# A change to a kernel

A Trainium2 kernel in raw Bass. Each change is traced through the code before it is run; then its result is given, and at the end why.

## The inputs

From the reference program:

~~~python
D_MODEL = 1024
BATCH = 1
SEQ = 256
DEPTH = 2
N_A_LAYERS = DEPTH // 2
N_B_LAYERS = DEPTH - N_A_LAYERS
N_DENSE = (DEPTH + 1) // 2
N_MOE = DEPTH // 2
DN_HEADS = 8
DN_DK = 128
DN_DV = 128
DN_CONV = 4
DN_CHUNK = 64
SW_Q_HEADS = 16
SW_KV_HEADS = 4
SW_HEAD_DIM = 64
SW_WINDOW = 128
SW_BLOCK = 128
D_FF = 2816
N_EXPERTS = 8
TOP_K = 2
D_EXPERT = 2816
DEEP_ALPHA = (2 * DEPTH) ** 0.25
DEEP_BETA = (8 * DEPTH) ** -0.25
LN_EPS = 1e-5
RMS_EPS = 1e-6
kernel_name = "yoco_deltanet_swa_sink_alibi_moe_deepnorm"
_drawn_inputs = setup_inputs
def setup_inputs(seed: int = 0) -> dict:
    key = jax.random.key(seed)
    ks = jax.random.split(key, 20)
    f32 = jnp.float32
    D = D_MODEL
    def nrm(k, shape, scale):
        return jax.random.normal(k, shape, f32) * scale
    dn_in_width = 2 * DN_HEADS * DN_DK + 2 * DN_HEADS * DN_DV + 2 * DN_HEADS
    dt = jnp.exp(jax.random.uniform(ks[3], (N_A_LAYERS, DN_HEADS), f32,
                                    math_log(1e-3), math_log(1e-1)))
    dt_bias = dt + jnp.log(-jnp.expm1(-dt))
    n_kv = SW_KV_HEADS * SW_HEAD_DIM
    w_k = nrm(ks[7], (D, n_kv), D ** -0.5)
    w_v = nrm(ks[8], (D, n_kv), D ** -0.5 * DEEP_BETA)
    return {
        "x": jax.random.normal(ks[0], (BATCH, SEQ, D), f32),
        "dn_w_in": nrm(ks[1], (N_A_LAYERS, D, dn_in_width), D ** -0.5),
        "dn_conv_w": nrm(ks[2], (N_A_LAYERS, DN_CONV, 2 * DN_HEADS * DN_DK + DN_HEADS * DN_DV), DN_CONV ** -0.5),
        "dn_a_log": jnp.log(jax.random.uniform(ks[4], (N_A_LAYERS, DN_HEADS), f32, 1.0, 16.0)),
        "dn_dt_bias": dt_bias,
        "dn_norm_w": 1.0 + nrm(ks[5], (N_A_LAYERS, DN_DV), 0.02),
        "dn_w_out": nrm(ks[6], (N_A_LAYERS, DN_HEADS * DN_DV, D), (DN_HEADS * DN_DV) ** -0.5 * DEEP_BETA),
        "w_kv_shared": jnp.concatenate([w_k, w_v], axis=1),
        "sw_w_q": nrm(ks[9], (N_B_LAYERS, D, SW_Q_HEADS * SW_HEAD_DIM), D ** -0.5),
        "sw_sinks": nrm(ks[10], (N_B_LAYERS, SW_Q_HEADS), 1.0),
        "sw_w_out": nrm(ks[11], (N_B_LAYERS, SW_Q_HEADS * SW_HEAD_DIM, D), (SW_Q_HEADS * SW_HEAD_DIM) ** -0.5 * DEEP_BETA),
        "ffn_w_gu": nrm(ks[12], (N_DENSE, D, 2 * D_FF), D ** -0.5),
        "ffn_w_down": nrm(ks[13], (N_DENSE, D_FF, D), D_FF ** -0.5 * DEEP_BETA),
        "moe_w_router": nrm(ks[14], (N_MOE, D, N_EXPERTS), D ** -0.5),
        "moe_w_gu": nrm(ks[15], (N_MOE, N_EXPERTS, D, 2 * D_EXPERT), D ** -0.5),
        "moe_w_down": nrm(ks[16], (N_MOE, N_EXPERTS, D_EXPERT, D), D_EXPERT ** -0.5 * DEEP_BETA),
        "ln_g": 1.0 + nrm(ks[17], (DEPTH, 2, D), 0.02),
        "ln_b": nrm(ks[18], (DEPTH, 2, D), 0.02),
    }
def setup_inputs(seed=0):
    import zlib
    import numpy as np
    out = dict(_drawn_inputs(seed))
    spreads = {}
    factors = {'dn_norm_w': 8.0, 'sw_sinks': 4.658}
    for name, (base, spread) in spreads.items():
        noise = np.random.default_rng([zlib.crc32(name.encode()), seed]).standard_normal(out[name].shape)
        drawn = base * np.exp(spread * noise) if base else spread * noise
        out[name] = __import__('jax').numpy.asarray(drawn.astype(out[name].dtype))
    for name, factor in factors.items():
        out[name] = (out[name] * factor).astype(out[name].dtype)
    return out
~~~

## The kernel

This version passes the check below. Parts that the changes do not touch are left out, as marked.

~~~python
from contextlib import ExitStack
import concourse.bass as bass
from concourse import mybir
ALU = mybir.AluOpType
ACT = mybir.ActivationFunctionType
AX = mybir.AxisListType
F32 = mybir.dt.float32
F32R = mybir.dt.float32r
U32 = mybir.dt.uint32
I32 = mybir.dt.int32
P = 128
BIG = 1.0e30
# ... lines 13 to 15 left out
AHEAD = 3
def trunk(nc, x_in, w_in, conv_w, a_log, dt_bias, norm_w, w_out, w_kv, w_q, sinks, w_o, w_gu, w_down,
          w_router, moe_gu, moe_down, ln_g, ln_b, out):
    _, T, D = x_in.shape
    NB = T // P
    KD = D // P
    H = a_log.shape[1]
    DK = P
    TAPS = conv_w.shape[1]
    QKV = conv_w.shape[2] // P
# ... lines 26 to 28 left out
    HD = w_kv.shape[1] // (2 * HKV)
    FF = w_down.shape[1]
    FC = FF // 256
    E = w_router.shape[2]
    ALPHA = float(4 ** 0.25)
# ... lines 34 to 40 left out
    U_Q = U_KV + 2
    U_O = U_Q + 4
    U_MOE = U_O + 4
    CHUNKS = FF // 512 + 1
    GU_E = 4 * (CHUNKS - 1) + 2
# ... lines 46 to 52 left out
    with ctx:
        def sb(name, shape, dt=F32, where=None):
            return (where or ctx).enter_context(nc.sbuf_tensor(name, shape, dt))
        def sem(name):
            return ctx.enter_context(nc.semaphore(name))
# ... lines 58 to 63 left out
        ident = sb("ident", [P, P])
        ones = sb("ones", [P, P])
        tri_incl = sb("tri_incl", [P, P])
# ... lines 67 to 71 left out
        ps = ctx.enter_context(nc.psum_tensor("ps", [P, 8, 512], F32))
# ... lines 73 to 113 left out
        with ExitStack() as a:
# ... lines 115 to 121 left out
            oT_lo = sb("oT_lo", [P, KD, T], F32R, where=a)
# ... lines 123 to 128 left out
        xg = sb("xg", [P, D])
        xg_hi = sb("xg_hi", [P, KD, P], F32R)
        xg_lo = sb("xg_lo", [P, KD, P], F32R)
        sgE = sb("sgE", [P, 2, 512])
        actE = sb("actE", [P, 2, 512])
        hE_hi = sb("hE_hi", [P, 2 * FC, P], F32R)
# ... lines 135 to 165 stand in the diff
        hi_ready, lo_ready, unit_used = sem("hi_ready"), sem("lo_ready"), sem("unit_used")
        x_here, small_here, bcast_here = sem("x_here"), sem("small_here"), sem("bcast_here")
        ln_here, sink_here = sem("ln_here"), sem("sink_here")
        consts = sem("consts")
        turned, turn_hi, turn_lo = sem("turned"), sem("turn_hi"), sem("turn_lo")
        ln_var, ln_rstd, ln_done = sem("ln_var"), sem("ln_rstd"), [sem(f"ln_done{b}") for b in range(NB)]
        conv_step, tap_ready, silu_done = sem("conv_step"), sem("tap_ready"), sem("silu_done")
        z_done, cw_turned, cw_here = sem("z_done"), sem("cw_turned"), sem("cw_here")
        ab_cut, ab_mm, ab_here = sem("ab_cut"), sem("ab_mm"), sem("ab_here")
        g_act, g_dve, g_pe = sem("g_act"), sem("g_dve"), sem("g_pe")
        block0_done, x_scaled = sem("block0_done"), sem("x_scaled")
        q_turned, q_squared, k_squared, ss_here, rk_here = (
            sem(n) for n in ("q_turned", "q_squared", "k_squared", "ss_here", "rk_here"))
        kv_turned, kv_taken = sem("kv_turned"), sem("kv_taken")
        gdiff, gmin, decay_here, dmul = sem("gdiff"), sem("gmin"), sem("decay_here"), sem("dmul")
        kback, kback_taken = sem("kback"), sem("kback_taken")
        kk_mm, kk_taken, kq_taken, kq_decayed = (sem(n) for n in ("kk_mm", "kk_taken", "kq_taken", "kq_decayed"))
        kscaled, qg_here = sem("kscaled"), sem("qg_here")
        inv_id, inv_p, inv_pc, inv_r, inv_rc = (sem(f"inv_{n}") for n in ("id", "p", "pc", "r", "rc"))
        scan_mm, scan_ev = sem("scan_mm"), sem("scan_ev")
        o_mm, o_sq, o_ms, o_rms, o_done = (sem(f"o_{n}") for n in ("mm", "sq", "ms", "rms", "done"))
        zn_done = sem("zn_done")
        ffn_silu, ffn_act, ffn_hi, ffn_lo = sem("ffn_silu"), sem("ffn_act"), sem("ffn_hi"), sem("ffn_lo")
        kB_act, kB_dve, vB_here, qB_here = sem("kB_act"), sem("kB_dve"), sem("vB_here"), sem("qB_here")
# ... lines 190 to 200 stand in the diff
        y_out, y_there, y_free = sem("y_out"), sem("y_there"), sem("y_free")
        picked_here = [sem(f"picked_here{b}") for b in range(NB)]
        out_done = sem("out_done")
        dve_chain, act_chain, pool_chain = sem("dve_chain"), sem("act_chain"), sem("pool_chain")
# ... lines 205 to 207 left out
        z_v = w_in[0][:, QKV * P:QKV * P + D].rearrange("(a k p) (c n) -> a c p k n", p=P, k=4, n=512)
        out_v = w_out[0].rearrange("(u k p) n -> u p k n", p=P, k=2)
        gu_v = columns(w_gu[0], 0, 2 * FF, 256)
        down_v = w_down[0].rearrange("(u k p) n -> u p k n", p=P, k=2)
        kv_v = columns(w_kv, 0, 2 * HKV * HD, 256)
# ... lines 213 to 221 stand in the diff
        def slot(buf, j):
            return buf[:, j % (RAW if buf is raw else CUT), :]
        def xT_part(buf, s):
            return buf[:, 4 * (s % 2):4 * (s % 2) + 4, (s // 2) * P:(s // 2) * P + P]
        @block.sync
        def _(sp_):
            def load(j, it, src, view, **dims):
# ... lines 229 to 274 left out
            sp_.wait_ge(route_here, 1)
# ... lines 276 to 278 left out
            for b in range(NB):
                sp_.wait_ge(ln_done[b], 4)
# ... lines 281 to 283 left out
        def _(pool):
            n = [0]
            def link(ins):
                n[0] += 1
                ins.then_inc(pool_chain, 1)
            def settle():
                pool.wait_ge(pool_chain, n[0])
            def select(t, op, fill, base, pattern, mult):
                settle()
                link(pool.affine_select(out=t, in_=t, compare_op=op, fill=fill, base=base,
                                        pattern=pattern, channel_multiplier=mult))
# ... lines 295 to 325 left out
            pool.sem_inc(consts, 1)
# ... lines 327 to 334 left out
            for gr in range(4):
                s = slice(4 * gr, 4 * gr + 4)
                pool.tensor_tensor(Nm[:, s, :], Nm[:, s, :],
                                   nbeta[:, gr // 2, 4 * (gr % 2):4 * (gr % 2) + 4].unsqueeze(2).to_broadcast([P, 4, P]),
                                   ALU.mult).then_inc(dmul, 1)
# ... lines 340 to 342 left out
            for c, s in ((0, egl), (1, eg)):
                pool.tensor_tensor(kt[:, c, :, :], kt[:, c, :, :],
                                   s[:, :].unsqueeze(2).to_broadcast([P, H, P]), ALU.mult).then_inc(kscaled, 1)
            for gr in range(4):
                s = slice(4 * gr, 4 * gr + 4)
                pool.wait_ge(kq_taken, gr + 1)
                pool.tensor_tensor(DT[:, s, :], DT[:, s, :], Tm[:, s, :], ALU.mult).then_inc(kq_decayed, 1)
            pool.wait_ge(g_act, 7)
            pool.wait_ge(kk_mm, 4)
            pool.tensor_tensor(conv[:, 0:H, P:T], conv[:, 0:H, P:T], eG[:, :, :], ALU.mult).then_inc(qg_here, 1)
            pool.wait_ge(z_done, 4)
            pool.wait_ge(bcast_here, 48)
            for b in range(NB):
                v = zn[:, b, :].rearrange("p (h d) -> p h d", h=H)
                pool.tensor_tensor(v, v, nw[:, :].unsqueeze(1).to_broadcast([P, H, P]), ALU.mult).then_inc(zn_done, 1)
# ... lines 358 to 360 left out
            def norm(i):
                for b in range(NB):
                    pool.wait_ge(ln_var, 2 * i + b + 1)
                    rsqrt(lnrs[:, b:b + 1], lnve[:, b:b + 1]).then_inc(ln_rstd, 1)
                if i < 3:
                    pool.wait_ge(ln_done[0], i + 1)
# ... lines 367 to 384 stand in the diff
            norm(1)
            link(pool.memset(kT2[64:128, :, 0, :], 0.0))
            link(pool.memset(kT2[0:64, :, 1, :], 0.0))
            settle()
            pool.dma_start(sk[:, :], sinks[0].partition_broadcast(P)).then_inc(sink_here, 16)
            for c, (base, op) in enumerate(((0, ALU.is_ge), (P, ALU.is_gt), (0, ALU.is_ge))):
                d = dist[:, c * P:(c + 1) * P]
                link(pool.iota(d, [[-1, P]], base=base, channel_multiplier=1, allow_small_or_imprecise_dtypes=True))
                if c == 1:
                    select(d, ALU.is_gt, BIG, 0, [[1, P]], -1)
                else:
                    select(d, ALU.is_ge, BIG, 0, [[-1, P]], 1)
# ... lines 397 to 414 stand in the diff
                for s in range(E * p + E - 1, E * p + E + 1):
                    pool.wait_ge(y_there, 16 * s)
                    pool.sem_inc(y_free, 1)
            pool.sem_inc(y_free, 1)
            gathers(0)
            pool.wait_ge(route_here, 1)
# ... lines 421 to 427 stand in the diff
                                            bass.IndirectOffsetOnAxis(ap=row[:, i, b, :], axis=0)
                                            ).then_inc(picked_here[b], 16)
            norm(3)
# ... lines 431 to 439 left out
        def _(act):
# ... lines 441 to 447 left out
            def copy(dst, src, scale=1.0):
                return act.activation(dst, src, ACT.Copy, scale=scale)
            def turn(i):
                for s in range(4):
                    act.wait_ge(turned, 4 * i + s + 1)
                    copy(xT_part(xT_hi, s), ps[:, 4 + s, :].rearrange("p (k t) -> p k t", k=4)).then_inc(turn_hi, 1)
            act.dma_start(wab[:, :, :], w_in[0][:, QKV * P + D:].rearrange("(k p) n -> p k n", p=P)).then_inc(wab_here, 16)
            act.dma_start(cw_rows[:, :], conv_w[0].rearrange("a (c p) -> (a c) p", p=P)).then_inc(small_here, 16)
            act.wait_ge(wab_here, 16)
            copy(wab_hi[:, :, :], wab[:, :, :]).then_inc(ab_cut, 1)
# ... lines 458 to 460 left out
            copy(cw[:, :], ps[:, 0, 0:TAPS * QKV]).then_inc(cw_here, 1)
# ... lines 462 to 464 left out
            def project(u):
                used(U_QKV + u)
                for m in range(2):
                    t = 2 * u + m
                    act.activation(conv[:, t, :], ps[:, t % 4, 0:T], ACT.Copy,
                                   scale=cw[:, (TAPS - 1) * QKV + t:(TAPS - 1) * QKV + t + 1]).then_inc(tap_ready, 1)
# ... lines 471 to 484 left out
            act.activation(sp[0][:, :, :], ab[:, :, 0:H], ACT.Exp, scale=-1.0).then_inc(g_act, 1)
# ... lines 486 to 541 left out
            def take(first, end):
                for i, (dst, bank) in list(enumerate(scan_moves()))[first:end]:
                    act.wait_ge(scan_mm, i + 1)
                    act.activation(dst, ps[:, bank, :].rearrange("p (h c) -> p h c", h=4), ACT.Copy,
                                   scale=-1.0 if i in (2, 3) else 1.0).then_inc(scan_ev, 1)
# ... lines 547 to 580 left out
            for m in range(2):
                copy(kT2[0:64, 2 * m, 0, :], ps[0:64, m, 0:T]).then_inc(kB_act, 1)
                copy(kT2[64:128, 2 * m, 1, :], ps[0:64, m, 0:T]).then_inc(kB_act, 1)
            cut_hi(U_KV + 1 + AHEAD)
            def queries(u):
                used(U_Q + u)
                for m in range(2):
                    copy(qT[:, 2 * u + m, :], ps[:, Q_BANK[u % 2], m * T:(m + 1) * T],
                         scale=float(HD) ** -0.5).then_inc(qB_here, 1)
            def exps(gi):
# ... lines 591 to 597 left out
                act.activation(ske[:, st, :, :], ske[:, st, :, :], ACT.Exp).then_inc(sc_exp, 1)
            def turn_probs(gi):
                for r in range(3):
                    n_ = 3 * gi + r
                    act.wait_ge(pt_mm, n_ + 1)
                    copy(pT[:, 4 * r:4 * r + 4, :], ps[:, 4 + n_ % 2, :].rearrange("p (h q) -> p h q", h=4)).then_inc(pt_taken, 1)
            def attended(gi):
                act.wait_ge(pv_mm, gi + 1)
                copy(oT_hi[:, 2 * gi:2 * gi + 2, :], ps[:, 6, :].rearrange("p (k t) -> p k t", k=2)).then_inc(pv_hi, 1)
# ... lines 607 to 622 left out
            exps(3)
            attended(2)
            cut_hi(U_O + 0 + AHEAD)
            turn_probs(3)
# ... lines 627 to 640 stand in the diff
                    for i in range(2):
                        act.wait_ge(xg_turned, 2 * s + i + 1)
                        copy(xg_hi[:, 4 * i:4 * i + 4, :], ps[:, 6 + i, :].rearrange("p (k s) -> p k s", k=4)).then_inc(xg_hi_here, 1)
                def round_h(s, c):
                    act.wait_ge(ff_turned, CHUNKS * s + c + 1)
                    n_ = 4 if c < CHUNKS - 1 else 2
                    copy(hE_hi[:, 4 * c:4 * c + n_, :], ps[:, 6 + c % 2, 0:n_ * P].rearrange("p (m s) -> p m s", m=n_)).then_inc(h_hi, 1)
                def turn_of(it, last):
                    for b in range(2):
                        s = E * p + b + 2 * it
                        for l in range(PER_E):
# ... lines 652 to 657 stand in the diff
                                    used(j, it)
                                    act.activation(sgE[:, c % 2, 0:256], ps[:, 2 * (c % 2), 0:256], ACT.Silu).then_inc(silu_here, 1)
                                elif c < CHUNKS - 1 and t == 0 and a == 1:
                                    used(j, it)
# ... lines 662 to 664 left out
                            elif l == GU_E:
                                round_h(s, CHUNKS - 2)
                            elif l == GU_E + 2:
                                round_h(s, CHUNKS - 1)
                            elif l == GU_E + 5:
                                if not (last and b == 1):
                                    round_xg(s + 1)
                            elif l == PER_E - 1:
                                act.wait_ge(y_free, s + 1)
                                used(j, it)
                                copy(ysb[:, :], ps[:, 4:6, :].rearrange("p b n -> p (b n)")).then_inc(y_out, 1)
                                act.wait_ge(y_out, s + 2)
                                act.dma_start(ys_v[p][b + 2 * it], ysb[:, :]).then_inc(y_there, 16)
                if p:
                    for l in range(AHEAD):
# ... lines 680 to 687 stand in the diff
            experts(0)
            act.wait_ge(route_here, 1)
            full = act.value_load(cint[0:1, 0:1], min_val=0, max_val=T)
            with act.If(full > P):
                experts(1)
        @block.vector
        def _(dve):
            n = [0]
            def link(ins):
                n[0] += 1
                ins.then_inc(dve_chain, 1)
            def settle():
                dve.wait_ge(dve_chain, n[0])
            def step(ins):
                link(ins)
                settle()
            def cut_lo(j, it=0):
                dve.wait_ge(hi_ready, j + 1 + PER_IT * it)
                dve.tensor_tensor(slot(lo, j), slot(raw, j), slot(hi, j).bitcast(F32), ALU.subtract).then_inc(lo_ready, 1)
            def used(j, it=0):
                dve.wait_ge(unit_used, j + 1 + PER_IT * it)
            def turn(i):
                for s in range(4):
                    dve.wait_ge(turn_hi, 4 * i + s + 1)
                    dve.tensor_tensor(xT_part(xT_lo, s), ps[:, 4 + s, :].rearrange("p (k t) -> p k t", k=4),
                                      xT_part(xT_hi, s).bitcast(F32), ALU.subtract).then_inc(turn_lo, 1)
            def norm(i, bank, last=None):
                for b in range(NB):
# ... lines 716 to 725 left out
                    settle()
                    step(dve.bn_aggr(bnmv[:, b, :], bnst[:, b, :, :].rearrange("p q s -> p (q s)")))
                    dve.tensor_scalar(lnve[:, b:b + 1], bnmv[:, b, 1:2], 1e-5, None, ALU.add).then_inc(ln_var, 1)
                    if b == 0:
                        dve.wait_ge(ln_here, 32 * (i + 1))
                    step(dve.scalar_tensor_tensor(out=x[:, b, :], in0=x[:, b, :], scalar=bnmv[:, b, 0:1], in1=lng[:, :],
                                                  op0=ALU.subtract, op1=ALU.mult))
                    dve.wait_ge(ln_rstd, 2 * i + b + 1)
                    dve.scalar_tensor_tensor(out=x[:, b, :], in0=x[:, b, :], scalar=lnrs[:, b:b + 1], in1=lnb[:, :],
                                             op0=ALU.mult, op1=ALU.add).then_inc(ln_done[b], 1)
            def over(v, width=P):
                return v.unsqueeze(2).to_broadcast([P, v.shape[1], width])
# ... lines 738 to 744 stand in the diff
            cut_lo(0)
            cut_lo(1)
            cut_lo(2)
            dve.wait_ge(cw_here, 1)
            def project(u):
                for d in range(1, TAPS):
                    for m in range(2):
# ... lines 752 to 757 left out
                        dve.scalar_tensor_tensor(out=conv[:, t, d:T], in0=ps[:, t % 4, 0:T - d], scalar=cw[:, w:w + 1],
                                                 in1=conv[:, t, d:T], op0=ALU.mult, op1=ALU.add).then_inc(conv_step, 1)
# ... lines 760 to 768 left out
            dve.scalar_tensor_tensor(out=sp[2][:, :, :], in0=sp[1][:, :, :], scalar=-1.0, in1=sp[1][:, :, :],
                                     op0=ALU.mult, op1=ALU.max).then_inc(g_dve, 1)
# ... lines 771 to 773 left out
            dve.tensor_scalar(sp[4][:, :, :], sp[3][:, :, :], 1.0, None, ALU.add).then_inc(g_dve, 1)
# ... lines 775 to 787 left out
            dve.scalar_tensor_tensor(out=g[:, :, :], in0=sp[1][:, :, :], scalar=-1.0,
                                     in1=ea[:, :].unsqueeze(1).to_broadcast([P, NB, H]),
                                     op0=ALU.mult, op1=ALU.mult).then_inc(g_dve, 1)
# ... lines 791 to 794 left out
            dve.tensor_tensor(sp[0][:, 0, :], ps[:, 6, 2 * H:3 * H], G[:, 0, :], ALU.subtract).then_inc(g_dve, 1)
            project(6)
            for gr in range(4):
                s = slice(4 * gr, 4 * gr + 4)
                dve.wait_ge(g_pe, 2 + gr)
                dve.tensor_tensor(Nm[:, s, :], ps[:, 4 + gr, :].rearrange("p (h c) -> p h c", h=4),
                                  over(G[:, gr // 2, 4 * (gr % 2):4 * (gr % 2) + 4]), ALU.subtract).then_inc(gdiff, 1)
# ... lines 802 to 818 left out
            for i in range(8):
# ... lines 820 to 824 left out
                src = ps[:, 4 + gr, :].rearrange("p (h d) -> p h d", h=4)
# ... lines 826 to 920 left out
            dve.wait_ge(consts, 4)
            def scores(gi):
# ... lines 923 to 940 left out
                dve.tensor_tensor(ske[:, st, :, :], skb, smax[:, st, :, :], ALU.subtract).then_inc(sc_max, 1)
            def probs(gi):
# ... lines 943 to 947 left out
                dve.tensor_tensor(sS[:, st, :, P:3 * P], sS[:, st, :, P:3 * P], over(sinv[:, st, 1, :], 2 * P),
                                  ALU.mult).then_inc(sc_prob, 1)
            def attended(gi):
                dve.wait_ge(pv_hi, gi + 1)
                s = slice(2 * gi, 2 * gi + 2)
                dve.tensor_tensor(oT_lo[:, s, :], ps[:, 6, :].rearrange("p (k t) -> p k t", k=2),
                                  oT_hi[:, s, :].bitcast(F32), ALU.subtract).then_inc(pv_lo, 1)
# ... lines 955 to 958 left out
            cut_lo(U_Q + 1 + AHEAD)
# ... lines 960 to 962 left out
            cut_lo(U_Q + 2 + AHEAD)
# ... lines 964 to 966 left out
            cut_lo(U_Q + 3 + AHEAD)
            attended(2)
            probs(3)
            cut_lo(U_O + 0 + AHEAD)
# ... lines 971 to 1031 stand in the diff
                    for i in range(2):
                        dve.wait_ge(xg_hi_here, 2 * s + i + 1)
                        dve.tensor_tensor(xg_lo[:, 4 * i:4 * i + 4, :], ps[:, 6 + i, :].rearrange("p (k s) -> p k s", k=4),
                                          xg_hi[:, 4 * i:4 * i + 4, :].bitcast(F32), ALU.subtract).then_inc(xg_here, 1)
                def rest_h(s, c):
                    dve.wait_ge(h_hi, CHUNKS * s + c + 1)
                    n_ = 4 if c < CHUNKS - 1 else 2
                    dve.tensor_tensor(hE_lo[:, 4 * c:4 * c + n_, :], ps[:, 6 + c % 2, 0:n_ * P].rearrange("p (m s) -> p m s", m=n_),
                                      hE_hi[:, 4 * c:4 * c + n_, :].bitcast(F32), ALU.subtract).then_inc(h_here, 1)
                def turn_of(it, last):
                    for b in range(2):
                        s = E * p + b + 2 * it
                        for l in range(PER_E):
                            j = base + PER_E * b + l
                            if l < GU_E:
                                c, t, a = chunk_unit(l)
                                if c == CHUNKS - 1 and a == 1:
                                    used(j, it)
                                    dve.wait_ge(silu_here, CHUNKS * s + c + 1)
                                    dve.tensor_tensor(actE[:, c % 2, 0:256], sgE[:, c % 2, 0:256], ps[:, 2 * (c % 2), 256:512],
                                                      ALU.mult).then_inc(act_here, 1)
                                elif c < CHUNKS - 1 and t == 1 and a == 1:
                                    used(j, it)
                                    dve.wait_ge(silu_here, CHUNKS * s + c + 1)
                                    dve.tensor_tensor(actE[:, c % 2, :], sgE[:, c % 2, :], ps[:, 2 * (c % 2) + 1, :],
                                                      ALU.mult).then_inc(act_here, 1)
                            if not (last and PER_E * b + l + AHEAD >= PER_IT):
                                cut_lo(j + AHEAD, it)
                            if l < GU_E:
                                if 1 <= c < CHUNKS - 1 and t == 1 and a == 0:
                                    rest_h(s, c - 1)
                            elif l == GU_E:
                                rest_h(s, CHUNKS - 2)
                            elif l == GU_E + 2:
                                rest_h(s, CHUNKS - 1)
                            elif l == GU_E + 5:
# ... lines 1068 to 1077 stand in the diff
            experts(0)
            full = dve.value_load(cint[0:1, 0:1], min_val=0, max_val=T)
            with dve.If(full > P):
                experts(1)
            dve.wait_ge(x_scaled, 1)
            for b in range(NB):
                dve.wait_ge(picked_here[b], 32)
                for i in range(2):
                    step(dve.scalar_tensor_tensor(out=x[:, b, :], in0=picked[:, b, i, :], scalar=gw[:, b, 2 + i:3 + i],
                                                  in1=x[:, b, :], op0=ALU.mult, op1=ALU.add))
            norm(3, None)
        @block.tensor
        def _(pe):
            def mm(dst, lhsT, rhs, start, stop):
                return pe.matmul(dst, lhsT, rhs, start=start, stop=stop)
            def ready(j, it=0):
                pe.wait_ge(lo_ready, j + 1 + PER_IT * it)
            def turn(i, src, made=None):
                for s in range(4):
                    if made is not None:
                        made(s)
                    for q in range(4):
                        last = pe.transpose(ps[:, 4 + s, q * P:(q + 1) * P], src(s // 2, 4 * (s % 2) + q), ident[:, :])
                    last.then_inc(turned, 1)
            def turn_x(i, norms):
                turn(i, lambda b, k: x[:, b, k * P:(k + 1) * P],
                     lambda s: pe.wait_ge(ln_done[s // 2], norms) if s % 2 == 0 else None)
            def turned_in(i):
                pe.wait_ge(turn_lo, 4 * i + 4)
# ... lines 1107 to 1153 left out
            def small_product(dst, w_hi, w_lo):
                for k in range(KD):
                    mm(dst, w_hi[:, k, :], xT_hi[:, k, :], k == 0, False)
                    mm(dst, w_hi[:, k, :], xT_lo[:, k, :], False, False)
                    last = mm(dst, w_lo[:, k, :], xT_hi[:, k, :], False, k == KD - 1)
                return last
# ... lines 1160 to 1286 left out
            for c in range(FC):
                if c >= 3:
                    pe.wait_ge(ffn_act, c - 2)
                for t in range(2):
                    bank = 2 * (c % 3) + t
# ... lines 1292 to 1346 left out
            pe.wait_ge(consts, 4)
# ... lines 1348 to 1356 left out
            pe.wait_ge(sc_bias, 4)
            pe.wait_ge(qB_here, 8)
            project_out(0)
            attend(3)
# ... lines 1361 to 1393 stand in the diff
                            last = pe.transpose(ps[:, 6 + i, q * P:(q + 1) * P], xg[:, k * P:(k + 1) * P], ident[:, :])
                        last.then_inc(xg_turned, 1)
                def turn_h(s, c):
                    pe.wait_ge(act_here, CHUNKS * s + c + 3)
                    pe.wait_ge(h_here, CHUNKS * s + c + 1)
                    for m in range(4 if c < CHUNKS - 1 else 2):
                        last = pe.transpose(ps[:, 6 + c % 2, m * P:(m + 1) * P], actE[:, c % 2, m * P:(m + 1) * P], ident[:, :])
                    last.then_inc(ff_turned, 1)
                def turn_of(it, final):
                    for b in range(2):
                        s = E * p + b + 2 * it
                        for l in range(PER_E):
# ... lines 1406 to 1424 left out
                            else:
                                d = l - GU_E
                                pe.wait_ge(h_here, CHUNKS * s + d // 2 + 3)
                                if d == 0:
                                    pe.wait_ge(y_out, s + 1)
# ... lines 1430 to 1432 left out
                                for kk in range(2):
                                    k = 2 * d + kk
                                    for n_, (h, w) in enumerate(((hE_hi, w_hi), (hE_hi, w_lo), (hE_lo, w_hi))):
                                        for i in range(2):
                                            last = mm(ps[:, 4 + i, :], h[:, k, :], w[:, kk, i * 512:(i + 1) * 512],
                                                      k == 0 and n_ == 0, k == 2 * FC - 1 and n_ == 2)
                                last.then_inc(unit_used, 1)
                                if d == 1:
                                    turn_h(s, CHUNKS - 1)
# ... lines 1442 to 1449 stand in the diff
            experts(0)
            full = pe.value_load(cint[0:1, 0:1], min_val=0, max_val=T)
            with pe.If(full > P):
# ... lines 1453 to 1468 left out
~~~

## The check

Each version is built for the chip and then run in the instruction-level simulator with its race detector on. The run must end, and the outputs must be finite and agree with the reference within bounds. A version can fail by a data race, a semaphore race, a deadlock, NaN or inf, wrong values, a read of memory that it has not written, or a refusal by the build. The simulator fills memory that was never written with NaN and refuses most reads of bytes that still belong to an earlier tile.

## Change 1, to the kernel above

~~~diff
--- before.py
+++ after.py
@@ -135,31 +135,26 @@
         hE_lo = sb("hE_lo", [P, 2 * FC, P], F32R)
         ysb = sb("ysb", [P, D])
         picked = sb("picked", [P, NB, 2, D])
-        oneh = sb("oneh", [P, NB, E, P])
-        iota = sb("iota", [P, 2, P])
-        token = sb("token", [P, NB])
+        xTf = sb("xTf", [P, KD, T])
+        oneh = sb("oneh", [P, NB, P])
+        iota = sb("iota", [P, P])
         first_row = sb("first_row", [P, E])
-        idx = sb("idx", [P, 2, E], I32)
         prow = sb("prow", [P, 2, NB, E])
         psum_row = sb("psum_row", [P, 2, NB, 1])
         row = sb("row", [P, 2, NB, 1], I32)
-        tri_strict = sb("tri_strict", [P, P])
         wr = sb("wr", [P, KD, E])
-        wr_hi = sb("wr_hi", [P, KD, E], F32R)
-        wr_lo = sb("wr_lo", [P, KD, E], F32R)
-        rev = sb("rev", [P, E])
-        lgT = sb("lgT", [E, T])
-        lg = sb("lg", [P, NB, E])
-        lg2 = sb("lg2", [P, NB, E])
-        eq = sb("eq", [P, NB, E])
-        oh1 = sb("oh1", [P, NB, E])
-        oh2 = sb("oh2", [P, NB, E])
+        before = sb("before", [P, E, E])
+        beaten = sb("beaten", [P, NB * E, 2 * E])
+        tied = sb("tied", [P, NB * E, E])
+        lgs = sb("lgs", [P, NB, E])
+        rank = sb("rank", [P, NB, E])
+        pick = sb("pick", [P, 2, NB, E])
+        top = sb("top", [P, 2, NB, E])
+        m12 = sb("m12", [P, 2, NB, 1])
         sel = sb("sel", [P, NB, E])
-        m1 = sb("m1", [P, NB, 1])
-        m2 = sb("m2", [P, NB, 1])
-        rr = sb("rr", [P, NB, 1])
         gw = sb("gw", [P, NB, 4])
-        pos = sb("pos", [P, NB, E])
+        place = sb("place", [P, NB, E])
+        rowno = sb("rowno", [P, NB, E])
         cmax = sb("cmax", [P, 1])
         cint = sb("cint", [P, 1], I32)
         raw_in = [sem(f"raw_in{i}") for i in range(RAW)]
@@ -190,11 +185,10 @@
         sc_mm, sc_max, sc_exp, sc_prob = sem("sc_mm"), sem("sc_max"), sem("sc_exp"), sem("sc_prob")
         pt_mm, pt_taken, pv_mm, pv_hi, pv_lo = (sem(f"{n}") for n in ("pt_mm", "pt_taken", "pv_mm", "pv_hi", "pv_lo"))
         sc_bias = sem("sc_bias")
-        lgT_here, wab_here, wr_here = sem("lgT_here"), sem("wab_here"), sem("wr_here")
-        wr_cut, lg_mm, sel_here, w2_here = (sem(n) for n in ("wr_cut", "lg_mm", "sel_here", "w2_here"))
+        wab_here, wr_here = sem("wab_here"), sem("wr_here")
+        xT_act, xT_dve, lg_mm, sel_here, w2_here = (sem(n) for n in ("xT_act", "xT_dve", "lg_mm", "sel_here", "w2_here"))
         w2_arg, pos_mm, route_here = (sem(n) for n in ("w2_arg", "pos_mm", "route_here"))
-        xs_there, oneh_here, idx_mm, idx_here, row_here = (
-            sem(n) for n in ("xs_there", "oneh_here", "idx_mm", "idx_here", "row_here"))
+        oneh_here, row_here, xe_clear, dispatched = (sem(n) for n in ("oneh_here", "row_here", "xe_clear", "dispatched"))
         gathered, xg_turned, xg_hi_here, xg_here = (sem(n) for n in ("gathered", "xg_turned", "xg_hi_here", "xg_here"))
         silu_here, act_here, ff_turned, h_hi, h_here = (sem(n) for n in ("silu_here", "act_here", "ff_turned", "h_hi", "h_here"))
         ys_clear = sem("ys_clear")
@@ -213,9 +207,9 @@
         q_v = columns(w_q[0], 0, D, 256)
         o_v = w_o[0].rearrange("(u k p) n -> u p k n", p=P, k=2)
         mgu_v = moe_gu[0].rearrange("e (a k p) n -> a e p k n", p=P, k=4)
-        xs = nc.dram_tensor("xs", [T, D], F32).ap()
+        xe = nc.dram_tensor("xe", [E * 2 * P, D], F32).ap()
         ys = nc.dram_tensor("ys", [E * 2 * P, D], F32).ap()
-        xs_v = xs.rearrange("(b p) d -> b p d", p=P)
+        xe_v = xe.rearrange("(e q s) d -> q e s d", q=2, s=P)
         ys_v = ys.rearrange("(e q s) d -> q e s d", q=2, s=P)
         mdown_v = moe_down[0].rearrange("e (u k p) n -> u e p k n", p=P, k=2)
         block = ctx.enter_context(nc.Block())
@@ -367,18 +361,15 @@
                     pool.wait_ge(ln_done[1], i + 1)
                     load_ln((i + 1) // 2, (i + 1) % 2)
             norm(0)
-            link(pool.memset(tri_strict[:, :], 1.0))
-            select(tri_strict[:, :], ALU.is_gt, 0.0, 0, [[1, P]], -1)
-            for i in range(2):
-                link(pool.iota(iota[:, i, :], [[1, P]], base=i * P, channel_multiplier=0,
-                               allow_small_or_imprecise_dtypes=True))
-            link(pool.memset(oneh[:, 0, :, :], 0.0))
+            link(pool.memset(before[:, :, :], 1.0))
+            select(before[:, :, :], ALU.is_gt, 0.0, 0, [[1, E], [-1, E]], 0)
+            link(pool.iota(iota[:, :], [[1, P]], base=1, channel_multiplier=0, allow_small_or_imprecise_dtypes=True))
+            link(pool.memset(xTf[:, 0:4, :], 0.0))
             settle()
-            pool.dma_start(ys_v[1].rearrange("e s d -> s e d"),
-                           oneh[:, 0, :, :].rearrange("p e s -> p (e s)").unsqueeze(1).to_broadcast([P, E, D])).then_inc(ys_clear, 16)
-            link(pool.iota(token[:, :], [[P, NB]], base=0, channel_multiplier=1, allow_small_or_imprecise_dtypes=True))
-            link(pool.iota(first_row[:, :], [[2 * P, E]], base=0, channel_multiplier=0, allow_small_or_imprecise_dtypes=True))
-            link(pool.iota(rev[:, :], [[-1, E]], base=E, channel_multiplier=0, allow_small_or_imprecise_dtypes=True))
+            zeros = xTf[:, 0:4, :].rearrange("p k t -> p (k t)").unsqueeze(1)
+            pool.dma_start(xe.rearrange("(r s) d -> s r d", s=P), zeros.to_broadcast([P, 2 * E, D])).then_inc(xe_clear, 16)
+            pool.dma_start(ys_v[1].rearrange("e s d -> s e d"), zeros.to_broadcast([P, E, D])).then_inc(ys_clear, 16)
+            link(pool.iota(first_row[:, :], [[2 * P, E]], base=-1, channel_multiplier=0, allow_small_or_imprecise_dtypes=True))
             pool.dma_start(wr[:, :, :], w_router[0].rearrange("(k p) e -> p k e", p=P)).then_inc(wr_here, 16)
             settle()
             pool.sem_inc(consts, 1)
@@ -397,18 +388,19 @@
             settle()
             pool.sem_inc(consts, 1)
             norm(2)
+            pool.wait_ge(xe_clear, 16)
+            pool.wait_ge(row_here, 1)
+            for b in range(NB):
+                for i in range(2):
+                    pool.indirect_dma_start(xe, bass.IndirectOffsetOnAxis(ap=row[:, i, b, :], axis=0), x[:, b, :], None
+                                            ).then_inc(dispatched, 16)
+            pool.wait_ge(dispatched, 32 * NB)
             def gathers(p):
-                if p:
-                    pool.wait_ge(ys_clear, 16)
                 for e in range(E):
                     s = E * p + e
-                    pool.wait_ge(idx_here, 2 * p + min(e, 1) + 1)
-                    if s == 0:
-                        pool.wait_ge(xs_there, 16 * NB)
-                    else:
+                    if s:
                         pool.wait_ge(xg_turned, 2 * s)
-                    pool.indirect_dma_start(xg[:, :], None, xs, bass.IndirectOffsetOnAxis(ap=idx[:, p, e:e + 1], axis=0)
-                                            ).then_inc(gathered, 16)
+                        pool.dma_start(xg[:, :], xe_v[p][e]).then_inc(gathered, 16)
                     if e >= 2:
                         pool.wait_ge(y_there, 16 * (s - 1))
                         pool.sem_inc(y_free, 1)
@@ -421,7 +413,7 @@
             full = pool.value_load(cint[0:1, 0:1], min_val=0, max_val=T)
             with pool.If(full > P):
                 gathers(1)
-            pool.wait_ge(row_here, 1)
+            pool.wait_ge(ys_clear, 16)
             for b in range(NB):
                 for i in range(2):
                     pool.indirect_dma_start(picked[:, b, i, :], None, ys,
@@ -627,14 +619,11 @@
             attended(3)
             for u in range(1, 4):
                 cut_hi(U_O + u + AHEAD)
-            act.wait_ge(wr_here, 16)
-            copy(wr_hi[:, :, :], wr[:, :, :]).then_inc(wr_cut, 1)
-            for b in range(NB):
-                act.wait_ge(ln_done[b], 3)
-                act.dma_start(xs_v[b], x[:, b, :]).then_inc(xs_there, 16)
-            turn(4)
-            act.wait_ge(w2_arg, 1)
-            act.activation(gw[:, :, 1:2], gw[:, :, 0:1], ACT.Exp).then_inc(w2_here, 1)
+            def xT_copy(i):
+                act.wait_ge(turned, 16 + i + 1)
+                copy(xT_part(xTf, i), ps[:, 4 + i, :].rearrange("p (k t) -> p k t", k=4)).then_inc(xT_act, 1)
+            for i in range(3):
+                xT_copy(i)
             def experts(p):
                 base = U_MOE + p * E * PER_E
                 def round_xg(s):
@@ -652,6 +641,9 @@
                             j = base + PER_E * b + l
                             if not (last and PER_E * b + l + AHEAD >= PER_IT):
                                 cut_hi(j + AHEAD, it)
+                            if p == 0 and last and b == 0 and l == GU_E + 8:
+                                act.wait_ge(dispatched, 32 * NB)
+                                copy(x[:, :, :], x[:, :, :], scale=ALPHA).then_inc(x_scaled, 1)
                             if l < GU_E:
                                 c, t, a = chunk_unit(l)
                                 if c == CHUNKS - 1 and a == 1:
@@ -680,8 +672,8 @@
                         cut_hi(base + l)
                 round_xg(E * p)
                 if p == 0:
-                    act.wait_ge(xs_there, 16 * NB)
-                    copy(x[:, :, :], x[:, :, :], scale=ALPHA).then_inc(x_scaled, 1)
+                    act.wait_ge(w2_arg, 1)
+                    act.activation(gw[:, :, 1:2], gw[:, :, 0:1], ACT.Exp).then_inc(w2_here, 1)
                 with act.Fori(0, TURNS - 1) as it:
                     turn_of(it, False)
                 turn_of(TURNS - 1, True)
@@ -738,7 +730,6 @@
             dve.sem_inc(conv_step, 12)
             dve.sem_inc(act_here, 2)
             dve.sem_inc(h_here, 2)
-            dve.sem_inc(y_out, 1)
             dve.wait_ge(ab_cut, 1)
             dve.tensor_tensor(wab_lo[:, :, :], wab[:, :, :], wab_hi[:, :, :].bitcast(F32), ALU.subtract).then_inc(ab_cut, 1)
             turn(0)
@@ -971,61 +962,55 @@
             attended(3)
             cut_lo(U_O + 1 + AHEAD)
             norm(2, 0, U_O + 3)
-            dve.wait_ge(wr_cut, 1)
-            dve.tensor_tensor(wr_lo[:, :, :], wr[:, :, :], wr_hi[:, :, :].bitcast(F32), ALU.subtract).then_inc(wr_cut, 1)
-            turn(4)
-            dve.wait_ge(lg_mm, 1)
-            dve.tensor_copy(lgT[:, :], ps[0:E, 0, 0:T]).then_inc(lgT_here, 1)
+            dve.wait_ge(turned, 20)
+            dve.tensor_copy(xT_part(xTf, 3), ps[:, 7, :].rearrange("p (k t) -> p k t", k=4)).then_inc(xT_dve, 1)
+            each = [P, NB, E]
+            square = [P, NB * E, E]
+            other = lgs[:, :, :].unsqueeze(2).to_broadcast([P, NB, E, E])
+            own = lgs[:, :, :].unsqueeze(3).to_broadcast([P, NB, E, E])
+            def by_block(t):
+                return t.rearrange("p (b e) f -> p b e f", b=NB)
+            dve.wait_ge(consts, 3)
             dve.wait_ge(lg_mm, 2)
-            step(dve.tensor_copy(lg[:, :, :], ps[:, 0, 0:2 * E].rearrange("p (b e) -> p b e", b=NB)))
-            def first_max(src, m, oh):
-                bc = [P, NB, E]
-                step(dve.tensor_reduce(m[:, :, :], src[:, :, :], AX.X, ALU.max))
-                step(dve.tensor_tensor(eq[:, :, :], src[:, :, :], m[:, :, :].to_broadcast(bc), ALU.is_equal))
-                step(dve.tensor_tensor(eq[:, :, :], eq[:, :, :], rev[:, :].unsqueeze(1).to_broadcast(bc), ALU.mult))
-                step(dve.tensor_reduce(rr[:, :, :], eq[:, :, :], AX.X, ALU.max))
-                step(dve.tensor_tensor(oh[:, :, :], eq[:, :, :], rr[:, :, :].to_broadcast(bc), ALU.is_equal))
-            dve.wait_ge(consts, 3)
-            first_max(lg, m1, oh1)
-            step(dve.scalar_tensor_tensor(out=lg2[:, :, :], in0=oh1[:, :, :], scalar=-3.0e38, in1=lg[:, :, :],
-                                          op0=ALU.mult, op1=ALU.add))
-            first_max(lg2, m2, oh2)
-            dve.tensor_tensor(gw[:, :, 0:1], m2[:, :, :], m1[:, :, :], ALU.subtract).then_inc(w2_arg, 1)
-            dve.tensor_tensor(sel[:, :, :], oh1[:, :, :], oh2[:, :, :], ALU.add).then_inc(sel_here, 1)
-            dve.wait_ge(w2_here, 1)
-            step(dve.tensor_scalar(gw[:, :, 2:3], gw[:, :, 1:2], 1.0, None, ALU.add))
-            step(dve.reciprocal(gw[:, :, 2:3], gw[:, :, 2:3]))
-            step(dve.tensor_tensor(gw[:, :, 3:4], gw[:, :, 1:2], gw[:, :, 2:3], ALU.mult))
+            step(dve.tensor_copy(lgs[:, :, :], ps[:, 4, 0:NB * E].rearrange("p (b e) -> p b e", b=NB)))
+            link(dve.tensor_tensor(by_block(tied[:, :, :]), other, own, ALU.is_equal))
+            link(dve.tensor_tensor(by_block(beaten[:, :, 0:E]), other, own, ALU.is_gt))
+            settle()
+            step(dve.tensor_tensor(by_block(beaten[:, :, E:2 * E]), by_block(tied[:, :, :]),
+                                   before[:, :, :].unsqueeze(1).to_broadcast([P, NB, E, E]), ALU.mult))
+            step(dve.tensor_reduce(rank[:, :, :], by_block(beaten[:, :, :]), AX.X, ALU.add))
+            dve.tensor_scalar(sel[:, :, :], rank[:, :, :], 2.0, None, ALU.is_lt).then_inc(sel_here, 1)
+            dve.wait_ge(sel_here, 1)
             dve.wait_ge(pos_mm, 1)
-            step(dve.scalar_tensor_tensor(out=lg2[:, :, :], in0=ps[:, 1, 0:2 * E].rearrange("p (b e) -> p b e", b=NB),
-                                          scalar=1.0, in1=sel[:, :, :], op0=ALU.add, op1=ALU.mult))
-            step(dve.tensor_scalar(pos[:, :, :], lg2[:, :, :], -1.0, None, ALU.add))
-            dve.wait_ge(ys_clear, 16)
-            def slot_tokens(p):
-                for b in range(NB):
-                    last = dve.tensor_scalar(oneh[:, b, 0, :], iota[:, p, :], pos[:, b, 0:1], None, ALU.is_equal)
-                last.then_inc(oneh_here, 1)
-                for b in range(NB):
-                    last = dve.tensor_tensor(oneh[:, b, 1:E, :], iota[:, p, :].unsqueeze(1).to_broadcast([P, E - 1, P]),
-                                             over(pos[:, b, 1:E]), ALU.is_equal)
-                last.then_inc(oneh_here, 1)
-                dve.wait_ge(idx_mm, 2 * p + 1)
-                dve.tensor_copy(idx[:, p, 0:1], ps[:, 2, 0:1]).then_inc(idx_here, 1)
-                dve.wait_ge(idx_mm, 2 * p + 2)
-                dve.tensor_copy(idx[:, p, 1:E], ps[:, 3, 0:E - 1]).then_inc(idx_here, 1)
-            slot_tokens(0)
-            step(dve.tensor_reduce(cmax[:, :], ps[:, 1, 2 * E:3 * E], AX.X, ALU.max))
-            dve.tensor_copy(cint[:, :], cmax[:, :]).then_inc(route_here, 1)
-            for u in range(2, 4):
-                cut_lo(U_O + u + AHEAD)
-            step(dve.tensor_tensor(lg2[:, :, :], pos[:, :, :], first_row[:, :].unsqueeze(1).to_broadcast([P, NB, E]), ALU.add))
-            for i, oh in enumerate((oh1, oh2)):
-                link(dve.tensor_tensor(prow[:, i, :, :], oh[:, :, :], lg2[:, :, :], ALU.mult))
-            settle()
-            for i in range(2):
-                link(dve.tensor_reduce(psum_row[:, i, :, :], prow[:, i, :, :], AX.X, ALU.add))
-            settle()
-            dve.tensor_copy(row[:, :, :, :], psum_row[:, :, :, :]).then_inc(row_here, 1)
+            step(dve.tensor_tensor(place[:, :, :], ps[:, 5, 0:NB * E].rearrange("p (b e) -> p b e", b=NB), sel[:, :, :], ALU.mult))
+            for b in range(NB):
+                last = dve.tensor_scalar(oneh[:, b, :], iota[:, :], place[:, b, 0:1], None, ALU.is_equal)
+            last.then_inc(oneh_here, 1)
+            cut_lo(U_O + 2 + AHEAD)
+            def route():
+                for i in range(2):
+                    link(dve.tensor_scalar(pick[:, i, :, :], rank[:, :, :], float(i), None, ALU.is_equal))
+                link(dve.tensor_tensor(rowno[:, :, :], place[:, :, :], first_row[:, :].unsqueeze(1).to_broadcast(each), ALU.add))
+                settle()
+                for i in range(2):
+                    link(dve.tensor_tensor(prow[:, i, :, :], pick[:, i, :, :], rowno[:, :, :], ALU.mult))
+                    link(dve.tensor_tensor(top[:, i, :, :], pick[:, i, :, :], lgs[:, :, :], ALU.mult))
+                dve.wait_ge(pos_mm, 2)
+                link(dve.tensor_reduce(cmax[:, :], ps[:, 4, 2 * E:3 * E], AX.X, ALU.max))
+                settle()
+                dve.sem_inc(y_out, 1)
+                for i in range(2):
+                    link(dve.tensor_reduce(psum_row[:, i, :, :], prow[:, i, :, :], AX.X, ALU.add))
+                    link(dve.tensor_reduce(m12[:, i, :, :], top[:, i, :, :], AX.X, ALU.add))
+                dve.tensor_copy(cint[:, :], cmax[:, :]).then_inc(route_here, 1)
+                settle()
+                dve.tensor_copy(row[:, :, :, :], psum_row[:, :, :, :]).then_inc(row_here, 1)
+                dve.tensor_tensor(gw[:, :, 0:1], m12[:, 1, :, :], m12[:, 0, :, :], ALU.subtract).then_inc(w2_arg, 1)
+                cut_lo(U_O + 3 + AHEAD)
+                dve.wait_ge(w2_here, 1)
+                step(dve.tensor_scalar(gw[:, :, 2:3], gw[:, :, 1:2], 1.0, None, ALU.add))
+                step(dve.reciprocal(gw[:, :, 2:3], gw[:, :, 2:3]))
+                step(dve.tensor_tensor(gw[:, :, 3:4], gw[:, :, 1:2], gw[:, :, 2:3], ALU.mult))
             def experts(p):
                 base = U_MOE + p * E * PER_E
                 def rest_xg(s):
@@ -1068,10 +1053,11 @@
                                 if not (last and b == 1):
                                     rest_xg(s + 1)
                 if p:
-                    slot_tokens(p)
                     for l in range(AHEAD):
                         cut_lo(base + l)
                 rest_xg(E * p)
+                if p == 0:
+                    route()
                 with dve.Fori(0, TURNS - 1) as it:
                     turn_of(it, False)
                 turn_of(TURNS - 1, True)
@@ -1361,33 +1347,43 @@
             project_out(1)
             pe.wait_ge(pv_lo, HKV)
             to_tokens([U_O + 2, U_O + 3], 4, 2, False, True, halves(0), oT_hi, oT_lo, True)
-            turn_x(4, 3)
-            turned_in(4)
-            pe.wait_ge(wr_cut, 2)
-            small_product(ps[0:E, 0, 0:T], wr_hi, wr_lo).then_inc(lg_mm, 1)
-            pe.wait_ge(lgT_here, 1)
+            def logits(b):
+                for k in range(KD):
+                    last = mm(ps[:, 4, E * b:E * b + E], xTf[:, k, b * P:(b + 1) * P], wr[:, k, :], k == 0, k == KD - 1)
+                last.then_inc(lg_mm, 1)
+            def turn_block(b):
+                pe.wait_ge(ln_done[b], 3)
+                for i in range(2):
+                    for q in range(4):
+                        k = 4 * i + q
+                        last = pe.transpose(ps[:, 4 + 2 * b + i, q * P:(q + 1) * P], x[:, b, k * P:(k + 1) * P], ident[:, :])
+                    last.then_inc(turned, 1)
+            turn_block(0)
+            pe.wait_ge(wr_here, 16)
+            pe.wait_ge(xT_act, 2)
+            logits(0)
+            turn_block(1)
+            pe.wait_ge(xT_act, 3)
+            pe.wait_ge(xT_dve, 1)
+            logits(1)
+            pe.wait_ge(sel_here, 1)
+            mm(ps[:, 5, 0:E], tri_incl[:, :], sel[:, 0, :], True, True)
+            mm(ps[:, 5, E:2 * E], tri_incl[:, :], sel[:, 1, :], True, False)
+            mm(ps[:, 5, E:2 * E], ones[:, :], sel[:, 0, :], False, True).then_inc(pos_mm, 1)
             for b in range(NB):
-                last = pe.transpose(ps[:, 0, E * b:E * (b + 1)], lgT[:, b * P:(b + 1) * P], ident[0:E, 0:E])
-            last.then_inc(lg_mm, 1)
-            pe.wait_ge(sel_here, 1)
-            pe.wait_ge(consts, 3)
-            mm(ps[:, 1, 0:E], tri_strict[:, :], sel[:, 0, :], True, True)
-            mm(ps[:, 1, E:2 * E], tri_strict[:, :], sel[:, 1, :], True, False)
-            mm(ps[:, 1, E:2 * E], ones[:, :], sel[:, 0, :], False, True)
-            for b in range(NB):
-                last = mm(ps[:, 1, 2 * E:3 * E], ones[:, :], sel[:, b, :], b == 0, b == 1)
+                last = mm(ps[:, 4, 2 * E:3 * E], ones[:, :], sel[:, b, :], b == 0, b == 1)
             last.then_inc(pos_mm, 1)
-            def slot_tokens(p):
-                for bank, e0, e1 in ((2, 0, 1), (3, 1, E)):
-                    pe.wait_ge(oneh_here, 2 * p + min(e0, 1) + 1)
-                    for e in range(e0, e1):
-                        for b in range(NB):
-                            last = mm(ps[:, bank, e - e0:e - e0 + 1], oneh[:, b, e, :], token[:, b:b + 1], b == 0, b == NB - 1)
-                    last.then_inc(idx_mm, 1)
+            pe.wait_ge(oneh_here, 1)
+            for i in range(2):
+                for q in range(4):
+                    k = 4 * i + q
+                    for b in range(NB):
+                        last = mm(ps[:, 6 + i, q * P:(q + 1) * P], x[:, b, k * P:(k + 1) * P], oneh[:, b, :], b == 0, b == 1)
+                last.then_inc(xg_turned, 1)
             def experts(p):
                 base = U_MOE + p * E * PER_E
                 def turn_xg(s):
-                    pe.wait_ge(gathered, 16 * (s + 1))
+                    pe.wait_ge(gathered, 16 * s)
                     for i in range(2):
                         for q in range(4):
                             k = 4 * i + q
@@ -1442,8 +1438,8 @@
                                 if d == 4 and not (final and b == 1):
                                     pe.wait_ge(h_here, CHUNKS * s + CHUNKS + 2)
                                     turn_xg(s + 1)
-                slot_tokens(p)
-                turn_xg(E * p)
+                if p:
+                    turn_xg(E * p)
                 with pe.Fori(0, TURNS - 1) as it:
                     turn_of(it, False)
                 turn_of(TURNS - 1, True)
~~~

### Trace

1. Hunks in order.
 - Buffers: `xTf [P,KD,T]` is new, `oneh` shrinks to `[P,NB,P]`, `iota` to `[P,P]`. `tri_strict`, `token`, `idx`, `wr_hi/lo`, `lgT` go. `before`, `beaten`, `tied`, `rank`, `pick`, `top`, `place` and `rowno` arrive.
 - Semaphores: `xT_act`, `xT_dve`, `xe_clear`, `dispatched` added; `xs_there`, `idx_mm`, `idx_here`, `wr_cut`, `lgT_here` removed.
 - DRAM: `xs` becomes `xe [2048, D]`.
 - Pool setup: zeros come from `xTf[:, 0:4, :]`, read by two DMAs.
 - Pool routing: four scatters into `xe`; `gathers` uses plain loads; the two earlier `ys_clear` waits become one, before the final gather.
 - ACT: `xT_copy(0..2)`; the scaling of `x` moves to `l == GU_E + 8` of the last turn.
 - DVE: ranking by comparison, `route()`, and the `y_out` seed moved into it.
 - PE: `logits`, `turn_block`, counts, and a one-hot product for expert 0.

2. Space. Added bytes per partition: 8192+1024+512+256+1024+512+64+64+128+128+16+64+64 = 12048. Removed: 8192+1024+8+64+512+256+256+32+1024+320+24+64 = 11776. Growth is 272 bytes, too small to decide anything without the total.

3. Ranking. `other` at (b,e,f) is `lgs[b,f]` and `own` is `lgs[b,e]`. `before` keeps 1 where e − f > 0. `rank` therefore counts larger logits plus equal ones at a lower index, and `rank < 2` gives exactly two experts with the old tie rule. Each dependent read follows a `step`, a `settle` or `wait_ge(sel_here, 1)`. The arithmetic closes.

4. Positions. `tri_incl` gives inclusive counts, block 1 adds block 0 through `ones`, and multiplication by `sel` leaves 0 for unchosen tokens. `iota` starts at 1, so 0 never matches. `first_row` is 256e − 1, so place 1 of expert 3 becomes row 768. `prow` is summed over one nonzero entry. The indices are unique and within 0..2047.

5. PSUM banks. Block 0 is transposed into banks 4 and 5, block 1 into 6 and 7. `logits(0)` writes bank 4 after `xT_act` 2, when ACT has finished 4 and 5. `logits(1)` follows `xT_act` 3 and `xT_dve` 1. Is bank 4 rewritten with totals while DVE still reads logits? `sel_here` follows the copy to `lgs`, so no. DVE reads bank 5 while PE writes bank 4, which are different banks. `cmax` reads bank 4 after `pos_mm` 2, and `dve.sem_inc(y_out, 1)` after `settle` holds the down product off banks 4 and 5. Accumulation groups run one at a time within a bank, as the Trainium skill's PSUM page requires of groups that each start in one bank and quadrant.

6. Expert 0. `x` as lhsT with `oneh` gives the transposed selected tokens in banks 6 and 7, with two `xg_turned` increments, as one `turn_xg` would give. Those banks were read out before `lg_mm` 2. For s=1 the pool waits for `xg_turned` 2 and loads; PE waits for `gathered` 16. For s=7 PE waits for 112, after seven loads. For s=8 it waits for 128. The counts agree.

7. Deadlock? The pool waits for `row_here`, which comes from `route()` after `rest_xg(0)`. That needs only PE's one-hot product and ACT's rounding, neither of which waits for the pool. ACT waits for `w2_arg` before `experts` turns, and DVE waits for `w2_here` afterwards. `cut_lo(U_O + 3 + AHEAD)` needs a `cut_hi` issued earlier. The printed lines show no cycle.

8. Scaling of `x`. PER_E exceeds GU_E + 8 = 30, since eleven down units follow 22. ACT waits for `dispatched` 64, so the four scatter reads are over, and PE's product is covered by `xg_turned`. DVE waits for `x_scaled`. Closed.

9. Zeros source. The pool writes `link(pool.memset(xTf[:, 0:4, :], 0.0))`, settles, then starts `pool.dma_start(xe.rearrange(...), zeros...)` and the `ys_v[1]` fill, which add 16 to `xe_clear` and `ys_clear`. Both read `xTf[:, 0:4, 0:256]`. ACT later runs `copy(xT_part(xTf, i), ...)`: i=0 writes `[:, 0:4, 0:128]` and i=2 writes `[:, 0:4, 128:256]`, the same bytes. Does anything make ACT wait for the reads to end? Its only wait is `act.wait_ge(turned, 16 + i + 1)`.

10. Tracing `turned` back: PE waits for `ln_done[b]` 3, DVE for `ln_rstd`, the pool for `ln_var`. The pool's first `wait_ge(xe_clear, 16)` stands after `norm(2)`, and also before `row_here`, which itself follows the logits. `ys_clear` is waited only before the final gather. The pool's `settle()` counts `pool_chain`, not DMA completion. The old code had `dve.wait_ge(ys_clear, 16)` before overwriting the old source `oneh`; the diff removes it with no replacement on ACT. `xe_clear` is a new name, so unchanged left-out lines cannot wait for it.

11. Could later DMAs supply the order? PE waits for `wr_here` only after `turn_block(0)`, so i=0 is not covered by it. The pool also starts the `sk` load later, and `load_ln`, whose body is left out, is followed by DVE's `ln_here` waits. The Trainium skill's DMA page says the ordering an author has is the completion semaphore, and that sharing a queue is no substitute. The same page has each SWDGE engine's increment land after that engine's earlier writes, so on the chip a later pool DMA's full count may imply the fills ended. Whether the race detector credits that is not shown. By elapsed time the fills would normally be over.

12. The same omission for `ys_v[1]`: the old `if p: pool.wait_ge(ys_clear, 16)` kept second-pass stores behind the fill, and it is gone. That only matters if some expert has over 128 tokens, against a mean of 64, so it is secondary. Four scatters into `xe` are unordered among themselves, but their rows are distinct.

13. Weighing. Routing values, banks and counts hold. The earliest fault is the overwrite of `xTf[:, 0:4, :]` by ACT with no wait for either fill that reads it. The `ys_v[1]` ordering is second. The forecast is a data race on `xTf`, with doubt left by possible queue ordering.

Verdict before the run: it fails with a data race (chance of passing: 36 in 100).

### Result

The version passed the check.

## Why change 1 passed

A near version failed with a data race:

~~~text
PsumBankConflict: PSUM bank conflict (core 0): DVE READ(ps) and the earlier PE WRITE(ps) both use PSUM bank 5, partitions 0-31, and nothing orders them: the earlier instruction is PE instruction #3115 and engine DVE is only synchronized with PE instructions through #3113.
Prior Instruction I-9862 :  PE Matmult out=[dt.float32@ps_set+2576:[[4096, 128], [1, 8]]] in=[dt.float32@sel_set+8:[[16, 128], [1, 8]], dt.float32@ones_set:[[128, 128], [1, 128]]] start_tensor_calc=False stop_tensor_calc=True tile_size=(128, 128) tile_position=(0, 0)  update:S[pos_mm]++1
[cut]
~~~

From that version to this one:

~~~diff
--- before.py
+++ after.py
@@ -997,5 +997,5 @@
                     link(dve.tensor_tensor(top[:, i, :, :], pick[:, i, :, :], lgs[:, :, :], ALU.mult))
                 dve.wait_ge(pos_mm, 2)
-                link(dve.tensor_reduce(cmax[:, :], ps[:, 5, 2 * E:3 * E], AX.X, ALU.max))
+                link(dve.tensor_reduce(cmax[:, :], ps[:, 4, 2 * E:3 * E], AX.X, ALU.max))
                 settle()
                 dve.sem_inc(y_out, 1)
@@ -1372,5 +1372,5 @@
             mm(ps[:, 5, E:2 * E], ones[:, :], sel[:, 0, :], False, True).then_inc(pos_mm, 1)
             for b in range(NB):
-                last = mm(ps[:, 5, 2 * E:3 * E], ones[:, :], sel[:, b, :], b == 0, b == 1)
+                last = mm(ps[:, 4, 2 * E:3 * E], ones[:, :], sel[:, b, :], b == 0, b == 1)
             last.then_inc(pos_mm, 1)
             pe.wait_ge(oneh_here, 1)
~~~

The tightest place is the pair of products after `pos_mm` 1. DVE wakes there and reads `ps[:, 5, 0:NB*E]` into `place`, while PE runs on to the totals with no wait. `mm(ps[:, 4, 2 * E:3 * E], ones[:, :], sel[:, b, :], b == 0, b == 1)` puts them in bank 4. The near version used bank 5: offset 2576 is 5·512+16, columns 16 to 23, and the update is on `pos_mm`. Disjoint columns did not help, because the message's rule, also on the Trainium skill's PSUM page, is per bank and 32-partition quadrant, whatever the columns. DVE was synchronized through #3113, two short of #3115; the reader is likely the `place` read.

Bank 4 is safe: the `lgs` copy ends before `sel_here`, `cmax` waits for `pos_mm` 2, and `dve.sem_inc(y_out, 1)` after `settle()` holds back the down product.

The `xTf` overwrite was not flagged. A likely order: pool's `norm(1)` calls `load_ln` after the fills, DVE's `norm(2)` waits for `ln_here` 96, then come `ln_done[b]` 3, `turned` and `xT_copy`. The Trainium skill's DMA page has each SWDGE engine's increment land after that engine's earlier writes. `load_ln`'s body is left out, and how the detector credits this is not shown.

On a chip. No chip run of this version is shown, and a pass in the simulator leaves that open.

The trace in hindsight. Step 13 went wrong, and step 10 stopped short; the facts in step 9 hold. Step 13 took `act.wait_ge(turned, 16 + i + 1)` with no wait on `xe_clear` or `ys_clear` as proof of no order. Step 10 followed `turned` to `ln_done[b]` and `ln_rstd` but skipped `dve.wait_ge(ln_here, 32 * (i + 1))` in the same `norm`. Step 11 named that wait and the skill's ordering rule, then step 13 ranked the race first anyway. At i=2 the count is 96, and the printed `load_ln` call in pool's `norm(1)` follows both fills; that path could have been followed before the run.

The second suspected fault, stores of a second pass against the `ys_v[1]` fill, has the same removed wait in the passing version. The same completion order would likely cover it; whether the test's routing enters `experts(1)` is not shown. Step 5 did close the near version's risk correctly, and step 2's sums recount.

To carry over. When a change drops a wait on a pool DMA's semaphore, look for a later pool DMA whose full count the overwriting path already awaits before calling a race. When PE goes on after signalling a PSUM result without waiting for its reader, check that its next products use another bank or quadrant.
